# A change to a kernel

A Trainium2 kernel in raw Bass. Each change is traced through the code before it is run; then its result is given, and at the end why.

## The inputs

From the reference program:

~~~python
D_MODEL = 1024
BATCH = 1
SEQ = 1024
DEPTH = 1
HEAD_DIM = 64
FOX_HEADS = 8
FOX_WIDTH = FOX_HEADS * HEAD_DIM
MLSTM_HEADS = 8
MLSTM_QK_DIM = 32
MLSTM_V_DIM = 64
MLSTM_QK_WIDTH = MLSTM_HEADS * MLSTM_QK_DIM
MLSTM_V_WIDTH = MLSTM_HEADS * MLSTM_V_DIM
MIX_WIDTH = FOX_WIDTH + MLSTM_V_WIDTH
CONV_WIDTH = 4
FOX_BLOCK = 128
MLSTM_CHUNK = 64
SPLIT_WIDTHS = (FOX_WIDTH, FOX_WIDTH, FOX_WIDTH, FOX_HEADS,
                MLSTM_QK_WIDTH, MLSTM_QK_WIDTH, MLSTM_V_WIDTH,
                MLSTM_HEADS, MLSTM_HEADS, MLSTM_V_WIDTH)
IN_PROJ_WIDTH = sum(SPLIT_WIDTHS)
N_EXPERTS = 32
TOP_K = 4
D_EXPERT = D_MODEL
SWIGLU_ALPHA = 1.702
SWIGLU_LIMIT = 7.0
MOE_BLOCK = 128
NORM_EPS = 1e-5
kernel_name = "hymba_fox_mlstm_moe_layer"
_drawn_inputs = setup_inputs
def setup_inputs(seed: int = 0) -> dict:
    key = jax.random.key(seed)
    ks = jax.random.split(key, 20)
    n = jax.random.normal
    L = DEPTH
    return {
        "x": n(ks[0], (BATCH, SEQ, D_MODEL), jnp.float32),
        "attn_norm_w": 1.0 + 0.02 * n(ks[1], (L, D_MODEL), jnp.float32),
        "w_in": n(ks[2], (L, D_MODEL, IN_PROJ_WIDTH), jnp.float32) * D_MODEL ** -0.5,
        "fox_f_bias": 3.0 + 0.5 * n(ks[3], (L, FOX_HEADS), jnp.float32),
        "fox_q_norm_w": 1.0 + 0.02 * n(ks[4], (L, HEAD_DIM), jnp.float32),
        "fox_k_norm_w": 1.0 + 0.02 * n(ks[5], (L, HEAD_DIM), jnp.float32),
        "fox_out_norm_w": 1.0 + 0.02 * n(ks[6], (L, FOX_WIDTH), jnp.float32),
        "mlstm_conv_w": 0.5 * n(ks[7], (L, CONV_WIDTH, 2 * MLSTM_QK_WIDTH), jnp.float32),
        "mlstm_i_bias": 0.1 * n(ks[8], (L, MLSTM_HEADS), jnp.float32),
        "mlstm_f_bias": 3.0 + 0.5 * n(ks[9], (L, MLSTM_HEADS), jnp.float32),
        "mlstm_out_norm_w": 1.0 + 0.02 * n(ks[10], (L, MLSTM_V_WIDTH), jnp.float32),
        "w_out": n(ks[11], (L, MIX_WIDTH, D_MODEL), jnp.float32) * MIX_WIDTH ** -0.5,
        "moe_norm_w": 1.0 + 0.02 * n(ks[12], (L, D_MODEL), jnp.float32),
        "router_w": n(ks[13], (L, D_MODEL, N_EXPERTS), jnp.float32) * D_MODEL ** -0.5,
        "router_b": 0.01 * n(ks[14], (L, N_EXPERTS), jnp.float32),
        "expert_w_gate_up": n(ks[15], (L, N_EXPERTS, D_MODEL, 2 * D_EXPERT), jnp.float32) * D_MODEL ** -0.5,
        "expert_b_gate_up": 0.01 * n(ks[16], (L, N_EXPERTS, 2 * D_EXPERT), jnp.float32),
        "expert_w_down": n(ks[17], (L, N_EXPERTS, D_EXPERT, D_MODEL), jnp.float32) * D_EXPERT ** -0.5,
        "expert_b_down": 0.01 * n(ks[18], (L, N_EXPERTS, D_MODEL), jnp.float32),
    }
def setup_inputs(seed=0):
    import zlib
    import numpy as np
    out = dict(_drawn_inputs(seed))
    spreads = {}
    factors = {'mlstm_i_bias': 8.0, 'expert_b_gate_up': 8.0, 'expert_b_down': 8.0}
    for name, (base, spread) in spreads.items():
        noise = np.random.default_rng([zlib.crc32(name.encode()), seed]).standard_normal(out[name].shape)
        drawn = base * np.exp(spread * noise) if base else spread * noise
        out[name] = __import__('jax').numpy.asarray(drawn.astype(out[name].dtype))
    for name, factor in factors.items():
        out[name] = (out[name] * factor).astype(out[name].dtype)
    return out
~~~

## The kernel

This version passes the check below. Parts that the changes do not touch are left out, as marked.

~~~python
import math
import concourse.bass as bass
from concourse import mybir
P = 128
D = 1024
S = 1024
TT = S // P
KT = D // P
H = 8
HD = 64
QK = 32
AUG = HD + 2
SC = 2 * HD
VA = HD + 1
NE = 32
TOPK = 4
CH = 512
# ... lines 18 to 22 left out
UN = 64
NW = 3 * UN
SBMAX = S * TOPK // UN + NE
SLOTS = (SBMAX + 2) * UN
SSB = S * TOPK // NW + NE
NCH = 6
GU = 4
HC = CH // 2
C_FQ, C_FK, C_FV, C_FF, C_MQ, C_MV, C_MI, C_MF, C_MO = 0, 512, 1024, 1536, 1544, 2056, 2568, 2576, 2584
def layer_kernel(nc, A, out):
# ... lines 33 to 41 left out
    class Region:
        def __init__(self, at, size):
            self.at, self.end = at, at + size
        def take(self, name, shape, dt=f32):
# ... lines 46 to 48 left out
            t = nc.alloc_sbuf_tensor_at(name, shape, dt, offset=self.at)
            self.at += (n + 63) // 64 * 64
            assert self.at <= self.end, name
# ... lines 52 to 68 left out
    A_CONST = ext.at
    ones = ext.take("ones", [P, P])
    before = ext.take("before", [P, P])
# ... lines 72 to 77 left out
    A_TR = ext.at
    TR = ext.take("TR", [P, TT, P])
    E0 = ext.at
# ... lines 81 to 105 left out
    R = r1c.take("R", [P, S])
# ... lines 107 to 148 left out
    dY = dram("dY", [SLOTS, D])
# ... lines 150 to 228 left out
    def stage12():
# ... lines 230 to 262 left out
        with nc.Block() as block:
            @block.sync
            def _(sp):
# ... lines 266 to 289 left out
                def piece(t, s):
# ... lines 291 to 307 left out
                    elif t < TT:
# ... lines 309 to 779 left out
            def _(pe):
# ... lines 781 to 840 left out
                def piece(t, s):
# ... lines 842 to 851 left out
                    elif t < TT:
# ... lines 853 to 906 left out
    hots = Region(r3e.at, 4 * KB).take("hots", [P, H, P])
# ... lines 908 to 979 left out
    idxall = ext.take("idxall", [P, SBMAX + 2, 2], u32)
    tab = ext.take("tab", [1, SSB + 1, 3], i32)
# ... lines 982 to 985 left out
    E1 = ext.at
# ... lines 987 to 992 left out
    NUM = SBMAX + 4
# ... lines 994 to 997 left out
    iotaR = r5.take("iotaR", [P, UN])
# ... lines 999 to 1023 left out
    oneR = r5w.take("oneR", [P, 2, TOPK, UN])
    tokR = r5w.take("tokR", [P, 2, TOPK, UN], f32r)
# ... lines 1026 to 1041 left out
    r6e = Region(ext.at, 16 * KB)
    yb = r6e.take("yb", [P, 2, CH])
    yl = r6e.take("yl", [P, 2, CH])
    xg = r6e.take("xg", [P, 2, D])
    btT = Region(ext.at + 16 * KB, 2 * KB).take("btT", [P, 2, 2 * GU, NE])
    r6f = Region(ext.at + 16 * KB + 2304, nc.sbuf_usable_end - ext.at - 16 * KB - 2304)
# ... lines 1048 to 1050 left out
    sg = r6t.take("sg", [P, GU * NW])
    icur = r6f.take("icur", [P, 2], u32)
    bcur = r6f.take("bcur", [P, 2, 2 * GU])
# ... lines 1054 to 1061 left out
    def load_half(sp, c, e, hf):
        for g in range(2):
            ks = slice(hf * HK + 2 * g, hf * HK + 2 * g + 2)
            if c < GU:
                at = (c % 2) * D + (c // 2) * CH
                src = w_gu[bass.ds(e, 1), :, ks, at:at + CH]
            else:
                src = w_dn[bass.ds(e, 1), :, ks, (c - GU) * CH:(c - GU + 1) * CH]
# ... lines 1070 to 1084 left out
    def height(h):
        return P if h == 0 else UN
    def gather(pool, h):
        if h == 0:
            pool.indirect_dma_start(xg[:, 0], None, dH2, bass.IndirectOffsetOnAxis(ap=icur[:, 0:1], axis=0)).then_inc(s_xg[0], 16)
        else:
            pool.indirect_dma_start(xg[:, 1, 0:CH], None, dH2half, bass.IndirectOffsetOnAxis(ap=icur[:, 1:2], axis=0)).then_inc(s_xg[1], 16)
    HI, LO = (slice(0, P), slice(P, NW)), (slice(NW + UN, 2 * NW), slice(NW, NW + UN))
# ... lines 1093 to 1112 left out
    def stage3():
# ... lines 1114 to 1126 left out
        s_wb, s_rw, s_xr, s_st = s4("wb"), s4("rw"), [s4("x0"), s4("x1")], [s4("st0"), s4("st1")]
# ... lines 1128 to 1139 left out
        def on_sync(sp):
# ... lines 1141 to 1162 left out
            for b in range(S * TOPK // P, SLOTS // P):
                if b == S * TOPK // P:
                    sp.wait_ge(s_zero, 1)
                sp.dma_start(dY[b * P:(b + 1) * P, :].rearrange("p (a c) -> p a c", a=4), bc(zeros[:].unsqueeze(1), [P, 4, 2 * P])).then_inc(s_filled, 16)
# ... lines 1167 to 1178 left out
            for t in range(TT + 1):
# ... lines 1180 to 1191 left out
                if t >= 1:
                    sp.wait_ge(s_x1, 2 * t)
                    sp.dma_start(dX1[tok(t - 1), :], x1[:, (t - 1) % 2]).then_inc(s_st[(t - 1) % 2], 16)
# ... lines 1195 to 1200 left out
            for i in range(2):
                sp.wait_ge(s_st[i], 16 * HT)
                sp.wait_ge(s_sh[i], 16 * HT)
        def on_gpsimd(pool):
# ... lines 1205 to 1208 left out
            for at in (MROW, MROW + H):
                link(pool.affine_select(out=hots[:], in_=hots[:], compare_op=ALU.not_equal, fill=1.0,
                                        base=-at, pattern=[[-1, H], [0, P]], channel_multiplier=1))
# ... lines 1212 to 1253 left out
            pool.iota(iotaR[:], pattern=[[1, UN]], base=0, channel_multiplier=0, allow_small_or_imprecise_dtypes=True)
# ... lines 1255 to 1275 left out
            for i in range(2):
                pool.wait_ge(s_st[i], 16 * HT)
# ... lines 1278 to 1290 left out
        def on_scalar(act):
# ... lines 1292 to 1402 left out
            act.activation(idxall[0:UN, :, 0], ps[7][0:UN, 0:SBMAX + 2], ACT.Copy).then_inc(s_ix, 1)
            act.activation(idxall[UN:P, :, 0], ps[7][0:UN, 1:SBMAX + 3], ACT.Copy).then_inc(s_ix, 1)
            act.activation(idxall[0:UN, :, 1], ps[7][0:UN, 2:SBMAX + 4], ACT.Copy, scale=2.0).then_inc(s_ix, 1)
            act.activation(idxall[UN:P, :, 1], ps[7][0:UN, 2:SBMAX + 4], ACT.Identity, scale=2.0, bias=onec[0:UN, 0:1]).then_inc(s_ix, 1)
# ... lines 1407 to 1410 left out
        def on_vector(dve):
# ... lines 1412 to 1491 left out
            def residual(t, c):
# ... lines 1493 to 1495 left out
                if c == 0 and t >= 2:
                    dve.wait_ge(s_st[t % 2], 16 * (t // 2))
# ... lines 1498 to 1519 left out
            for t in range(TT):
# ... lines 1521 to 1528 left out
                if t in (3, 4):
                    dve.wait_ge(s_bt, 2)
                    at = 32 if t == 3 else 96
                    rows = slice(at, at + NE)
# ... lines 1533 to 1547 left out
            link(dve.tensor_scalar(nb[:], totals, 1.0 / UN, (UN - 1.0) / (2 * UN), ALU.mult, ALU.add))
# ... lines 1549 to 1552 left out
            link(dve.scalar_tensor_tensor(out=rank[:], in0=bc(bs[:].unsqueeze(1), [P, TT, NE]), scalar=float(UN), in1=ps[6][:, 0:TT * NE].rearrange("p (t e) -> p t e", e=NE), op0=ALU.mult, op1=ALU.add))
            link(dve.tensor_tensor(prod[:].rearrange("p (t k) e -> p t k e", k=TOPK), sel[:].rearrange("p (t k) e -> p t k e", k=TOPK), bc(rank[:].unsqueeze(2), [P, TT, TOPK, NE]), ALU.mult))
            link(dve.tensor_reduce(posf[:], prod[:], X, ALU.add))
            link(dve.tensor_scalar(posu[:], posf[:], 1.0 / UN, -(UN - 1.0) / (2 * UN), ALU.mult, ALU.add))
            link(dve.tensor_scalar(posu[:], posu[:], MAGIC, None, ALU.add))
            link(dve.tensor_scalar(posu[:], posu[:], -MAGIC, None, ALU.add))
            link(dve.scalar_tensor_tensor(out=posr[:], in0=posu[:], scalar=-float(UN), in1=posf[:], op0=ALU.mult, op1=ALU.add))
            for t in range(TT):
# ... lines 1561 to 1563 left out
                dve.tensor_tensor(oneR[:, t % 2], bc(iotaR[:].unsqueeze(1), [P, TOPK, UN]), bc(posr[:, ks].unsqueeze(2), [P, TOPK, UN]), ALU.is_equal).then_inc(s_one_r, 1)
# ... lines 1565 to 1586 left out
            dve.tensor_scalar(entf[:, 1:2], entf[:, 1:2], float(SBMAX - 1), None, ALU.min).then_inc(s_tab, 1)
# ... lines 1588 to 1593 left out
            dve.tensor_copy(tab[:].rearrange("a s j -> a j s"), ps[3][0:1, 0:3 * UN].rearrange("a (j s) -> a j s", j=3)[:, :, 0:SSB + 1]).then_inc(s_blocks, 1)
# ... lines 1595 to 1598 left out
        def on_tensor(pe):
# ... lines 1600 to 1616 left out
            def maxima_of_group(g):
# ... lines 1618 to 1621 left out
                for b in range(2):
# ... lines 1623 to 1625 left out
                    for i in range(per):
# ... lines 1627 to 1629 left out
                        for at, to in (((0, t * P), (t * P, w)) if t else ((0, w),)):
                            last = pe.matmul(o[:, i * w + at:i * w + to], QA[0:MROW, 0, head, tok(t)], KA[0:MROW, head, at:to], start=False, stop=i == per - 1 and to == w)
# ... lines 1632 to 1774 left out
            router(TT - 1)
            pe.wait_ge(s_bt, 1)
            for g in range(2):
                for i in range(2 * GU):
                    a, j = i // 4, i % 4
                    rows, at = slice(64 * a, 64 * a + NE), g * CH + j * P
                    last = pe.transpose(ps[a][:, (4 * g + i % 4) * NE:(4 * g + i % 4 + 1) * NE], braw[rows, at:at + P], ident[rows, rows])
            last.then_inc(s_bT, 1)
            pe.wait_ge(s_on, 1)
            for t in range(TT - 1):
                later_tiles(t)
            pe.matmul(ps[6][:, 0:NE], beforeR[:], selS[:, 0], start=False, stop=False)
            pe.matmul(ps[6][:, NE:(TT - 1) * NE], beforeR[:], selS[:, 1:TT - 1].rearrange("p t e -> p (t e)"), start=False, stop=False)
            later_tiles(TT - 1)
            pe.matmul(ps[6][:, (TT - 1) * NE:TT * NE], beforeR[:], selS[:, TT - 1], start=False, stop=True).then_inc(s_rank, 1)
            for t in range(TT):
                pe.wait_ge(s_tok_r, t + 1)
                pe.wait_ge(s_one_u, t + 1)
                for k in range(TOPK):
                    last = pe.matmul(ps[7][0:UN, 0:NUM], tokR[:, t % 2, k], oneU[:, t % 2, k], start=t == 0 and k == 0, stop=t == TT - 1 and k == TOPK - 1)
                last.then_inc(s_list, 1)
            pe.wait_ge(s_diag, 1)
            pe.matmul(ps[2][:, 0:SSB + 1], ones[:], diag[:], start=True, stop=True).then_inc(s_exp, 1)
            pe.wait_ge(s_tab, 1)
            for j in range(3):
                last = pe.matmul(ps[3][0:1, j * UN:j * UN + SSB + 1], entf[:, j:j + 1], ident[:, 0:SSB + 1], start=True, stop=True)
            last.then_inc(s_tb, 1)
            pe.wait_ge(s_ix, 4)
            for h in range(2):
                pe.wait_ge(s_xg[h], 16)
                tokens(pe, h)
        return on_sync, on_gpsimd, on_scalar, on_vector, on_tensor
    YR = 4
    r7 = Region(A_X, 128 * KB)
    yk = r7.take("yk", [P, YR, TOPK, D])
    acc = r7.take("acc", [P, TT, D])
    G3 = r7.take("G3", [P, TT, 3 * NE], f32r)
    GT = r7.take("GT", [P, S], f32r)
    bdr = r7.take("bdr", [P, D])
    bd3 = r7.take("bd3", [P, D], f32r)
    gdiag = r7.take("gdiag", [P, TT, P])
    def stage6():
        def s6(n):
            return sem("s6_" + n)
        s_mm, s_ea, s_up = s6("mm"), s6("evict_act"), s6("up")
        s_waited = s6("waited")
        held.extend([s_xT, s_xhi, s_x, s_blocks])
        s_a, s_aT, s_ahi, s_act = s6("a"), s6("aT"), s6("ahi"), s6("act")
        s_sg, s_clip = s6("sg"), s6("clip")
        s_ecur, s_hot, s_bcur, s_bu = s6("expert_now"), s6("hot"), s6("bias_now"), s6("bias_used")
        s_st, s_y0, s_warm = [s6("st0"), s6("st1")], s6("y0"), s6("warm")
        held.extend([*s_raw[0], *s_raw[1], *s_raw[2], s_hi, s_w, s_ic, *s_xg])
        s_yl = s6("left_rows")
        G2, N2, GN, N4 = 2 * GU, 2 * NCH, 4 * GU, 4 * NCH
        def s7(n):
            return sem("s7_" + n)
        s_x1, s_picked, s_sum, s_sent = [s7("x0"), s7("x1")], [[s7(f"y{i}{k}") for k in range(TOPK)] for i in range(YR)], s7("acc"), s7("out")
        s_gd = s7("gates_diagonal")
        s_bd, s_bhi, s_blo, s_g3, s_gT, s_gt, s_yb, s_xb = s7("bias"), s7("bias_hi"), s7("bias_lo"), s7("gates3"), s7("gates_turned"), s7("gates_kept"), s7("y_bias"), s7("x_bias")
        HI_ALL, LEFT = slice(0, NW), slice(P, 2 * P)
        yfold = lo2[0:UN]
        def pick(n):
            return n // 8, n % 8 // 4, n % 4
        def superblocks(eng, narrow, wide):
            eng.wait_ge(s_blocks, 2)
            n = eng.value_load(nblk[0:1, 0:1], min_val=1, max_val=SSB)
            with eng.Fori(0, SSB) as s:
                with eng.If(s < n):
                    two = eng.value_load(tab[0:1, bass.ds(s, 1), 2:3], min_val=0, max_val=1)
                    with eng.If(two > 0):
                        wide(s)
                    with eng.Else():
                        narrow(s)
                with eng.Else():
                    eng.nop()
            return n
        def on_sync(sp):
            def wait(s_, value):
                sp.wait_ge(s_, value)
                sp.sem_inc(s_waited, 1)
# ... lines 1855 to 1886 stand in the diff
            load(sp, 4, 0)
            sp.wait_ge(s_w, 5)
            load_half(sp, 5, 0, 0)
            sp.wait_ge(s_y0, 1)
            for j in range(2):
                sp.dma_start(dY[0:P, j * CH:(j + 1) * CH], yb[:, j]).then_inc(s_st[j], 16)
            n = superblocks(sp, narrow, wide)
            for t in range(TT):
                sp.wait_ge(s_xb, t + 1)
                sp.dma_start(out2[tok(t), :], acc[:, t]).then_inc(s_sent, 16)
            sp.wait_ge(s_sent, 16 * TT)
            for i in range(3):
                for hf in range(2):
                    wait(s_raw[i][hf], n * 64 + (64 if i < 2 or hf == 0 else 32))
        def on_gpsimd(pool):
            def wait(s_, value):
                pool.wait_ge(s_, value)
                pool.sem_inc(s_waited, 1)
            def columns(e):
                pool.tensor_copy(bcur[:], btT[:, :, :, bass.ds(e, 1)].rearrange("p g i a -> p g (i a)")).then_inc(s_bcur, 1)
            def biases(at, e, count):
                columns(e)
                pool.tensor_copy(ecur[:], expert[:, at]).then_inc(s_ecur, 1)
                wait(s_ecur, count)
                pool.tensor_scalar(hot_e[:], bc(rowkey[:].unsqueeze(2), [P, 2, P]), ecur[:, 0:1], None, ALU.is_equal).then_inc(s_hot, 1)
            def begin(s):
                fb = pool.value_load(tab[0:1, bass.ds(s + 1, 1), 1:2], min_val=0, max_val=SBMAX - 1)
                en = pool.value_load(tab[0:1, bass.ds(s + 1, 1), 0:1], min_val=0, max_val=NE - 1)
                wait(s_xT, s * 2 + 2)
                wait(s_xg[1], s * 16 + 16)
                pool.tensor_copy(icur[:], idxall[:, bass.ds(fb, 1)].rearrange("p u a -> p (u a)")).then_inc(s_ic, 1)
                wait(s_ic, s + 2)
                for h in range(2):
                    gather(pool, h)
                return en
            def narrow(s):
                en = begin(s)
                wait(s_bu, s + 1)
                biases(bass.ds(s + 1, 1), en, s + 2)
            def wide(s):
                en = begin(s)
                for i in range(G2):
                    at = (i % 2) * HC
                    wait(s_up, s * GN + (8 * (i // 4) + 4 + i % 4 + 1))
                    wait(s_a, s * G2 + (2 + max(0, i - 1)))
                    pool.tensor_scalar(u1[:, at:at + NW], zz[:, i % 2], LIMIT + 1.0, 1.0 - LIMIT, ALU.min, ALU.max).then_inc(s_clip, 1)
                wait(s_bu, s + 1)
                biases(bass.ds(s + 1, 1), en, s + 2)
            pool.sem_inc(s_hot, 1)
            pool.sem_inc(s_ecur, 1)
            columns(0)
            n = superblocks(pool, narrow, wide)
            wait(s_xg[0], n * 16 + 16)
            wait(s_xg[1], n * 16 + 16)
            def residual(t):
                pool.dma_start(acc[:, t], dX1[tok(t), :]).then_inc(s_x1[t % 2], 16)
            wait(s_hi, n * N2 + 6)
            wait(s_w, n * N2 + 5)
            for g in range(3):
                pool.dma_start(bdr[NE * g:NE * g + NE], b_dn).then_inc(s_bd, 16)
            residual(0)
            residual(1)
            for i in range(2):
                wait(s_st[i], n * 32 + 16)
            for t in range(TT):
                if t >= YR:
                    pool.wait_ge(s_sum, (TOPK - 1) * (t - YR + 1))
                    pool.wait_ge(s_yb, t - YR + 1)
                for k in range(TOPK):
                    pool.indirect_dma_start(yk[:, t % YR, k], None, dY, bass.IndirectOffsetOnAxis(ap=pos[:, t * TOPK + k:t * TOPK + k + 1], axis=0)).then_inc(s_picked[t % YR][k], 16)
                if t + 2 < TT:
                    pool.wait_ge(s_x1[t % 2], 16 * (t // 2 + 1))
                    residual(t + 2)
        def on_scalar(act):
            def act_hi(s, a):
                act.wait_ge(s_aT, s * G2 + (a + 1) * 4)
                act.activation(A2[:, 4 * a:4 * a + 4, HI[0]], ps[4 + a].rearrange("p (k c) -> p k c", k=4), ACT.Copy, scale=1.0 / ALPHA).then_inc(s_ahi, 4)
            def block_hi(s, i):
                act.wait_ge(s_a, s * G2 + (2 + i + 1))
                act.activation(A2[:, i, HI_ALL], qa[:, (i % 2) * HC:(i % 2) * HC + NW], ACT.Copy, scale=1.0 / ALPHA).then_inc(s_ahi, 1)
            def begin(s):
                act.wait_ge(s_warm, s + 1)
                act.activation(warm[:], onec[:], ACT.Silu).then_inc(s_warm, 1)
            def round_half(s, c, hf):
                if hf == 0:
                    act.wait_ge(s_mm, s * N4 + (4 * c + 4))
                act.wait_ge(s_raw[c % 3][hf], s * 64 + 32 * ((c + 3) // 3 + 1))
                split_hi(act, c % 3, hf)
            def round_next(s, c, late=None):
                round_half(s, c, 0)
# ... lines 1977 to 1984 stand in the diff
                        tokens_hi(act, c - GU, s * 2 + (c - GU + 3))
                    act.wait_ge(s_mm, s * N4 + (4 * c + 4))
                    if c < GU and c % 2 == 0:
                        act.wait_ge(s_a, s * G2 + (2 + 2 * c))
                        act.activation(sg[:, 0:CH], ps[0], ACT.Silu, scale=ALPHA).then_inc(s_ea, 8)
                    if c >= GU:
                        act.wait_ge(s_st[c % 2], s * 32 + 16)
                        act.activation(yb[:, c % 2], ps[2 * (c % 2)], ACT.Copy).then_inc(s_ea, 4)
                    if c == 2:
# ... lines 1994 to 1999 stand in the diff
                a, g, j = pick(n)
                if g == 1:
                    block_hi(s, 4 * a + j)
                    return
                act.wait_ge(s_up, s * GN + (n + 1))
# ... lines 2005 to 2010 stand in the diff
                    a, g, j = pick(n)
                    i, at = 4 * a + j, (n % 2) * NW
                    act.wait_ge(s_mm, s * N4 + (n + 1))
                    if n >= 2:
                        act.wait_ge(s_up, s * GN + (n - 1))
                    act.activation(lo2[:, at:at + NW], ps[n % 4][:, NW:2 * NW], ACT.Identity, bias=bcur[:, g, i:i + 1]).then_inc(s_ea, 1)
                    if n >= 1:
                        passed_on(s, n - 1)
                    if j == 1 and n > 4:
                        round_half(s, n // 4 - 1, 1)
                    if j == 3 and n < GN - 1:
                        round_half(s, n // 4, 0)
                passed_on(s, GN - 1)
                round_next(s, GU - 1)
                for c in range(GU, NCH):
                    tokens_hi(act, c - GU, s * 2 + (c - GU + 3))
                    act.wait_ge(s_mm, s * N4 + (4 * c + 2))
                    act.wait_ge(s_st[c % 2], s * 32 + 16)
                    act.activation(yb[:, c % 2], ps[2 * (c % 2)], ACT.Copy).then_inc(s_ea, 2)
# ... lines 2030 to 2036 stand in the diff
            act.wait_ge(s_w, n * N2 + 5)
            for t in range(TT):
                act.activation(gdiag[:, t], ident[:], ACT.Copy, scale=g4[:, t, 0:1]).then_inc(s_gd, 1)
            act.wait_ge(s_bd, 48)
            act.activation(bd3[0:3 * NE], bdr[0:3 * NE], ACT.Copy).then_inc(s_bhi, 1)
            act.wait_ge(s_gT, 1)
            act.activation(GT[0:3 * NE], pair(3, S)[0:3 * NE], ACT.Copy).then_inc(s_gt, 1)
        def on_vector(dve):
            def act_lo(s, a):
                dve.wait_ge(s_ahi, s * G2 + (a + 1) * 4)
                dve.scalar_tensor_tensor(out=A2[:, 4 * a:4 * a + 4, LO[0]], in0=ps[4 + a].rearrange("p (k c) -> p k c", k=4), scalar=1.0 / ALPHA,
                                         in1=A2[:, 4 * a:4 * a + 4, HI[0]].bitcast(f32), op0=ALU.mult, op1=ALU.subtract).then_inc(s_act, 4)
            def block_lo(s, i):
                dve.wait_ge(s_ahi, s * G2 + (i + 1))
                for h in range(2):
                    last = dve.scalar_tensor_tensor(out=A2[:, i, LO[h]], in0=qa[:, (i % 2) * HC:(i % 2) * HC + NW][:, HI[h]], scalar=1.0 / ALPHA,
                                                    in1=A2[:, i, HI[h]].bitcast(f32), op0=ALU.mult, op1=ALU.subtract)
                last.then_inc(s_act, 1)
            def second_half(s, c):
                split_lo(dve, (c + 2) % 3, 1, s * N2 + (2 * (c + 2) + 2))
            def first_half(s, c):
                split_lo(dve, c % 3, 0, s * N2 + (2 * (c + 3) + 1))
            def narrow(s):
                dve.sem_inc(s_clip, G2)
                dve.wait_ge(s_yl, s * 2 + 2)
                dve.sem_inc(s_yl, 2)
                for c in range(NCH):
                    if c >= GU:
                        tokens_lo(dve, c - GU, s * 2 + (c - GU + 3))
                    if c == GU - 1:
                        act_lo(s, 0)
                    if c < GU and c % 2 == 1:
                        dve.wait_ge(s_mm, s * N4 + (4 * c + 4))
                        dve.wait_ge(s_a, s * G2 + (2 * c))
                        dve.tensor_scalar(u1[:], ps[2], LIMIT + 1.0, 1.0 - LIMIT, ALU.min, ALU.max).then_inc(s_up, 8)
                        dve.wait_ge(s_up, s * GN + (4 * c + 4))
                        dve.wait_ge(s_ea, s * N4 + (4 * c + 12))
                        dve.scalar_tensor_tensor(out=qa[:], in0=sg[:, 0:CH], scalar=TOP, in1=u1[:], op0=ALU.min, op1=ALU.mult).then_inc(s_a, 4)
                    second_half(s, c)
                    if c == GU - 1:
                        act_lo(s, 1)
                    first_half(s, c)
            def wide(s):
                for n in range(GN):
                    a, g, j = pick(n)
                    i, at = 4 * a + j, (n % 2) * NW
                    dve.wait_ge(s_ea, s * N4 + (n + 9))
                    if n >= 2 and pick(n - 2)[1] == 0:
                        dve.wait_ge(s_sg, s * G2 + (4 * pick(n - 2)[0] + pick(n - 2)[2] + 1))
                    dve.tensor_tensor(zz[:, n % 2, HI[0]], ps[n % 4][:, HI[0]], lo2[:, at + UN:at + NW], ALU.add)
                    dve.tensor_tensor(zz[:, n % 2, HI[1]], ps[n % 4][:, HI[1]], lo2[:, at:at + UN], ALU.add).then_inc(s_up, 1)
                    if n == 8:
                        block_lo(s, 3)
                    if g == 1:
                        if j >= 1:
                            block_lo(s, i - 1)
                        dve.wait_ge(s_clip, s * G2 + (i + 1))
                        dve.wait_ge(s_sg, s * G2 + (i + 1))
                        dve.scalar_tensor_tensor(out=qa[:, (i % 2) * HC:(i % 2) * HC + NW], in0=sg[:, j * NW:(j + 1) * NW], scalar=TOP, in1=u1[:, (i % 2) * HC:(i % 2) * HC + NW], op0=ALU.min, op1=ALU.mult).then_inc(s_a, 1)
                    if j == 0 and n >= 4:
                        first_half(s, n // 4 - 1)
                    if j == 2 and n < GN - 4:
                        second_half(s, n // 4)
                block_lo(s, G2 - 1)
                second_half(s, GU - 1)
                first_half(s, GU - 1)
                for c in range(GU, NCH):
                    tokens_lo(dve, c - GU, s * 2 + (c - GU + 3))
                    second_half(s, c)
                    dve.wait_ge(s_ea, s * N4 + (4 * c + 12))
                    dve.wait_ge(s_st[c % 2], s * 32 + 16)
                    dve.tensor_tensor(yl[0:UN, c % 2], ps[2 * (c % 2) + 1][0:UN], yfold, ALU.add).then_inc(s_yl, 1)
                    first_half(s, c)
            dve.sem_inc(s_a, 2)
            dve.sem_inc(s_ea, 8)
            dve.sem_inc(s_act, 2)
            dve.sem_inc(s_yl, 2)
            split_lo(dve, 1, 0, 3)
            split_lo(dve, 1, 1, 4)
            split_lo(dve, 2, 0, 5)
            dve.memset(yb[:], 0.0).then_inc(s_y0, 1)
# ... lines 2118 to 2135 left out
        def on_tensor(pe):
# ... lines 2137 to 2141 left out
            def product(s, o, c, left, ks):
                for k in ks:
                    if k % HK == 0:
                        pe.wait_ge(s_w, s * N2 + (2 * c + 1 + k // HK))
                    last = mm3(pe, o, left[:, k, HI[0]], left[:, k, LO[0]], VH[:, c % 3, k], VL[:, c % 3, k], c >= GU and k == 0, k == KT - 1)
# ... lines 2147 to 2160 left out
            def begin(s):
                pe.wait_ge(s_x, s * 2 + 2)
                pe.wait_ge(s_hot, s + 1)
            def narrow(s):
                begin(s)
                for c in range(NCH):
                    if c == NCH - 1:
                        next_tokens(1, s)
                    pe.wait_ge(s_ea, s * N4 + (4 * c + 4))
                    if c in (GU - 1, NCH - 1):
                        pe.wait_ge(s_up, s * GN + 4 * (c - 1))
                    o = ps[2 * (c % 2)]
                    if c < GU:
                        biased = bias_in(o, c)
                        if c == GU - 1:
# ... lines 2176 to 2179 left out
                    elif c == GU:
# ... lines 2181 to 2189 left out
            def wide(s):
                begin(s)
                for n in range(GN):
                    a, g, j = pick(n)
                    c, o = n // 4, ps[n % 4]
                    if n in (0, 2):
                        pe.wait_ge(s_ea, s * N4 + (2 * n + 4))
                        pe.wait_ge(s_yl, s * 2 + (n // 2 + 1))
# ... lines 2198 to 2212 left out
                for c in range(GU, NCH):
                    next_tokens(c - GU, s)
                    pe.wait_ge(s_up, s * GN + (2 * (c - GU) + 14))
                    o = ps[2 * (c % 2)]
                    if c == GU:
# ... lines 2218 to 2289 left out
~~~

## The check

Each version is built for the chip and then run in the instruction-level simulator with its race detector on. The run must end, and the outputs must be finite and agree with the reference within bounds. A version can fail by a data race, a semaphore race, a deadlock, NaN or inf, wrong values, a read of memory that it has not written, or a refusal by the build. The simulator fills memory that was never written with NaN and refuses most reads of bytes that still belong to an earlier tile. The race detector takes semaphore waits and drains, with what follows from them, as order. Queue order serves between TensorE's matmuls and transposes, except in the row-tile case below; on another engine it does not order a compute instruction's write after an earlier compute instruction's read, whatever the distance. It also counts as data races, when nothing orders them, two engines on one PSUM bank and 32-partition quadrant, reads included; two matmuls from different row tiles of one tiling mode into one bank and quadrant; and two Pool instructions in which different Q7 cores both read or both write the same 16 partitions, the cores being counted from each operand's start partition. A wait on an engine's compute instruction covers its earlier compute instructions. Most reads of SBUF or PSUM bytes last written under another tensor's name are refused, padding included.

## Change 1, to the kernel above

~~~diff
--- before.py
+++ after.py
@@ -1855,32 +1855,19 @@
             def begin(s):
                 e = sp.value_load(tab[0:1, bass.ds(s, 1), 0:1], min_val=0, max_val=NE - 1)
                 en = sp.value_load(tab[0:1, bass.ds(s + 1, 1), 0:1], min_val=0, max_val=NE - 1)
-                fb = sp.value_load(tab[0:1, bass.ds(s, 1), 1:2], min_val=0, max_val=SBMAX - 1)
-                return e, en, fb
+                return e, en
             def narrow(s):
-                e, en, fb = begin(s)
+                e, en = begin(s)
                 for c in range(NCH):
                     wait(s_w, s * N2 + (2 * (c + 2) + 2))
                     load_half(sp, (c + 5) % NCH, e if c == 0 else en, 1)
-                    if c >= GU:
-                        wait(s_ea, s * N4 + (4 * c + 12))
-                        for q in range(2):
-                            at = (c - GU) * CH + q * HC
-                            sp.dma_start(dY[bass.ds(fb * UN, P), at:at + HC], yb[:, c % 2, q * HC:(q + 1) * HC]).then_inc(s_st[c % 2], 16)
                     wait(s_w, s * N2 + (2 * (c + 3) + 1))
                     load_half(sp, c, en, 0)
             def wide(s):
-                e, en, fb = begin(s)
+                e, en = begin(s)
                 for c in range(NCH):
                     wait(s_w, s * N2 + (2 * (c + 2) + 2))
                     load_half(sp, (c + 5) % NCH, e if c == 0 else en, 1)
-                    if c >= GU:
-                        for h in range(2):
-                            if h == 0:
-                                wait(s_ea, s * N4 + (4 * c + 10))
-                            else:
-                                wait(s_yl, s * 2 + (c - GU + 3))
-                            sp.dma_start(dY[bass.ds(fb * UN + h * P, height(h)), (c - GU) * CH:(c - GU + 1) * CH], (yb[:, c % 2], yl[0:UN, c % 2])[h]).then_inc(s_st[c % 2], 16)
                     wait(s_w, s * N2 + (2 * (c + 3) + 1))
                     load_half(sp, c, en, 0)
             sp.wait_ge(s_w, 4)
@@ -1977,8 +1964,17 @@
                 if late is not None:
                     late()
                 round_half(s, c, 1)
+            def first_row(s):
+                return act.value_load(tab[0:1, bass.ds(s, 1), 1:2], min_val=0, max_val=SBMAX - 1)
+            def send(fb, s, c):
+                act.wait_ge(s_ea, s * N4 + (4 * c + 12))
+                act.dma_start(dY[bass.ds(fb * UN, P), (c - GU) * CH:(c - GU + 1) * CH], yb[:, c % 2]).then_inc(s_st[c % 2], 16)
+            def send_left(fb, s, c):
+                act.wait_ge(s_yl, s * 2 + (c - GU + 3))
+                act.dma_start(dY[bass.ds(fb * UN + P, UN), (c - GU) * CH:(c - GU + 1) * CH], yl[0:UN, c % 2]).then_inc(s_st[c % 2], 16)
             def narrow(s):
                 begin(s)
+                fb = first_row(s)
                 act.sem_inc(s_sg, G2)
                 for c in range(NCH):
                     if c >= GU:
@@ -1994,6 +1990,8 @@
                         act_hi(s, 0)
                     if c == GU - 1:
                         round_next(s, c, lambda: act_hi(s, 1))
+                    elif c >= GU:
+                        round_next(s, c, lambda: send(fb, s, c))
                     else:
                         round_next(s, c)
             def passed_on(s, n):
@@ -2005,6 +2003,7 @@
                 act.activation(sg[:, j * NW:(j + 1) * NW], zz[:, n % 2], ACT.Silu, scale=ALPHA).then_inc(s_sg, 1)
             def wide(s):
                 begin(s)
+                fb = first_row(s)
                 act.wait_ge(s_bcur, s + 1)
                 act.wait_ge(s_yl, s * 2 + 2)
                 for n in range(GN):
@@ -2030,7 +2029,10 @@
                     act.wait_ge(s_mm, s * N4 + (4 * c + 4))
                     act.wait_ge(s_yl, s * 2 + (c - GU + 2))
                     act.activation(yfold, ps[2 * (c % 2) + 1][UN:2 * UN], ACT.Copy).then_inc(s_ea, 2)
-                    round_next(s, c)
+                    round_half(s, c, 0)
+                    act.dma_start(dY[bass.ds(fb * UN, P), (c - GU) * CH:(c - GU + 1) * CH], yb[:, c % 2]).then_inc(s_st[c % 2], 16)
+                    send_left(fb, s, c)
+                    round_half(s, c, 1)
             act.activation(warm[:], onec[:], ACT.Silu).then_inc(s_warm, 1)
             n = superblocks(act, narrow, wide)
             act.wait_ge(s_hi, n * N2 + 6)
~~~

### Trace

1. Hunks in order.
- Sync `begin`: drops `fb` and its value_load of column 1 of `tab`.
- Sync `narrow`: drops the wait on `s_ea` and two dY stores per c in {4,5}, each adding 16 to `s_st[c % 2]`.
- Sync `wide`: drops the waits on `s_ea` (4c+10) and `s_yl`, and two stores of 16 each.
- Scalar: adds `first_row`, `send` (waits `s_ea`, one store of 128 x 512 from `yb`, +16) and `send_left` (waits `s_yl`, one store of 64 rows from `yl`, +16).
- Scalar `narrow`: loads `fb`; for c >= GU, calls `send` between the two rounding halves.
- Scalar `wide`: loads `fb`; `round_next` becomes half 0, an inline `yb` store (+16), `send_left` (+16), half 1.

2. Addresses and shapes. The old narrow stores covered columns (c-4)·512 + q·256 for q = 0, 1, from `yb[:, c % 2, q*HC:(q+1)*HC]`. The new one covers the same 512 columns in one transfer, [128, 512] on both sides. Wide keeps rows fb·64 to fb·64+127 from `yb`, and the next 64 from `yl[0:UN, c % 2]`. With fb at most SBMAX-1, the last row touched is below (SBMAX+2)·64 = SLOTS. A plain fp32 copy from the ACT queue is legal: the Trainium skill, in its DMA page, assigns plain transfers to SP or ACT. Nothing is out of range.

3. Does the scalar engine read `tab` after it is written? `superblocks` waits `s_blocks` >= 2 on each engine before the loop. `first_row` runs inside that loop on `tab`'s column 1, written by the vector `tensor_copy` that increments `s_blocks`. Scalar already reads column 2 of the same row under this wait, so the new read is covered.

4. Waits that left sync. Sync no longer increments `s_waited` for the removed waits; no printed line waits on that semaphore. The next question is whether the final sync or Pool waits depended on the removed ones. Sync's end waits on `s_xb`, `s_sent` and `s_raw`, and Pool's end waits on `s_st`. That last one needs a count.

5. Count of `s_st[0]` and `s_st[1]`. Before the loop, sync does `sp.dma_start(dY[0:P, ...], yb[:, j]).then_inc(s_st[j], 16)`: each is 16. Scalar waits `act.wait_ge(s_st[c % 2], s * 32 + 16)` before writing `yb[:, c % 2]`, in both narrow and wide; Pool ends with `wait(s_st[i], n * 32 + 16)`. So every superblock must add 32 to each semaphore.
- Old narrow: q = 0, 1, so 2·16 = 32 per c. It fits.
- Old wide: h = 0, 1, so 32. It fits.
- New wide: inline store 16 plus `send_left` 16, so 32. It fits.
- New narrow: `send` is one `dma_start` with `.then_inc(s_st[c % 2], 16)`. For c = 4 that is `s_st[0]` +16, and for c = 5 `s_st[1]` +16. It is 16 short.

6. Does anything else supply the missing 16 in narrow? `round_next(s, c, late)` calls `late()` once, between `round_half(s, c, 0)` and `round_half(s, c, 1)`. Scalar narrow's only manual increment is `act.sem_inc(s_sg, G2)`. Vector narrow increments `s_clip` and `s_yl` by hand, never `s_st`. Sync narrow now holds only `load_half`. Some tensor narrow lines are left out, but they are unchanged, and with the old 32 from the stores the count already matched the waits' 32 per superblock. No supply is visible.

7. Narrow run by hand. Take superblock 0 as narrow. At c = 4 the wait is 16 and is met; `yb` is written; `send` waits `s_ea` >= 28. The start value is 8, sg at c = 0 and 2 adds 8 each (24), and the yb copy adds 4 (28): met. `s_st[0]` reaches 32. Superblock 1, c = 4, asks 1·32+16 = 48 while 32 is the most there can be. Scalar stops; vector, tensor and sync then stop behind its missing roundings. If a middle superblock s is the first narrow one, the total after it is s·32+32, and the next asks s·32+48. If only the last is narrow, Pool's `n * 32 + 16` is not reached.

8. Do narrow superblocks occur? 1024·4 picks over 32 experts average 128 rows. `NW` is 192, and narrow handles up to 128 rows. A mean of exactly 128 with random routing leaves many experts at or below 128, so narrow superblocks are certain in practice.

9. New wide code, RAW on `yb`. Scalar issues `act.activation(yb[:, c % 2], ...).then_inc(s_ea, 2)`, then waits `s_mm` and `s_yl` (c-GU+2, an earlier round), writes `yfold`, runs `round_half(s, c, 0)` (waits on `s_mm` and `s_raw`) and starts the DMA on `yb`. No printed wait on `s_ea` stands before it, unlike `send`. `send_left`'s `s_yl` wait would cover it through vector's wait of 4c+12 on `s_ea`, but comes after the store. The skill's PSUM page says the sequencer waits only for dispatch of earlier engine instructions, not completion. So the `yb` store is unordered after its writer, unless `split_hi`, whose body is left out, waits on something later. This is a likely race, met in the first wide superblock.

10. The `yl` store: `send_left` waits `s_yl` >= 2s+(c-GU+3). At s = 0, c = 4 that is 3: 2 preset plus vector's first add. It is ordered. Vector's next write of `yl` waits on `s_st`, whose 32 includes both stores.

11. Ranking. The semaphore shortfall in narrow holds on every schedule and stops scalar in the superblock after the first narrow one. The `yb` race in wide comes earlier only if superblock 0 is wide; after a narrow superblock 0, scalar stalls on `s_st[0]` before it reaches any wide store. Expert 0's row count decides this and is not visible. The certain fault ranks first: the forecast is a hang, with a data race on `yb` as the alternative.

Verdict before the run: it deadlocks (chance of passing: 2 in 100).

### Result

The version failed with a data race.

~~~text
RaceCondition: Single-core race (core 0)
READ(yb_194) without proper synchronization with prior op WRITE(yb_194) which is Activation instruction #541, but this READ is only synchronized with Activation instructions through #537. The current op is SDMA packets on HWDGE queue of Activation (qActDynamicHW) engines 0,1,2,3,4,5,6,7,8,9,10,11,12,13,14,15 (#0 on engine 0).
Prior Instruction I-5751 : ACT Activation out=[dt.float32@yb_194_set:[[1024, 128], [1, 512]]] in=[dt.float32@banks0_1_set:[[1024, 128], [1, 512]], 0, 1, 0] func=ActivationFunctionType.Copy  update:S[s6_evict_act]+=2
Current Instruction I-5766 : ACT DMACopy out=[dt.float32@dY_set:R[Activation_tmp_5764][[1024, 128], [1, 512]], R64[Activation_bcreg1_lo:Activation_bcreg1_hi]] in=[dt.float32@yb_194_set:[[1024, 128], [1, 512]], R64[Activation_bcreg1_lo:Activation_bcreg1_hi]] queue=qActDynamicHW mode=Copy oob_is_err=True cce_op=AluOpType.bypass single_packet=False ant_dge_precooked=True  update:S[s6_st0]+=16
~~~

## Trying a fix

Step 9 found it: Activation #541 writes `yb` with +2 on `s6_evict_act`, while the wide DMACopy is synchronized only through #537. Step 9's store needs `send`'s wait on `s_ea`. Steps 5 and 7 name a second fault, 16 missing on `s_st` in narrow, mended here too.

~~~diff
--- before.py
+++ after.py
@@ -1967,7 +1967,10 @@
             def first_row(s):
                 return act.value_load(tab[0:1, bass.ds(s, 1), 1:2], min_val=0, max_val=SBMAX - 1)
-            def send(fb, s, c):
+            def send(fb, s, c, parts):
                 act.wait_ge(s_ea, s * N4 + (4 * c + 12))
-                act.dma_start(dY[bass.ds(fb * UN, P), (c - GU) * CH:(c - GU + 1) * CH], yb[:, c % 2]).then_inc(s_st[c % 2], 16)
+                w = CH // parts
+                for q in range(parts):
+                    at = (c - GU) * CH + q * w
+                    act.dma_start(dY[bass.ds(fb * UN, P), at:at + w], yb[:, c % 2, q * w:(q + 1) * w]).then_inc(s_st[c % 2], 16)
             def send_left(fb, s, c):
                 act.wait_ge(s_yl, s * 2 + (c - GU + 3))
@@ -1992,5 +1995,5 @@
                         round_next(s, c, lambda: act_hi(s, 1))
                     elif c >= GU:
-                        round_next(s, c, lambda: send(fb, s, c))
+                        round_next(s, c, lambda: send(fb, s, c, 2))
                     else:
                         round_next(s, c)
@@ -2031,5 +2034,5 @@
                     act.activation(yfold, ps[2 * (c % 2) + 1][UN:2 * UN], ACT.Copy).then_inc(s_ea, 2)
                     round_half(s, c, 0)
-                    act.dma_start(dY[bass.ds(fb * UN, P), (c - GU) * CH:(c - GU + 1) * CH], yb[:, c % 2]).then_inc(s_st[c % 2], 16)
+                    send(fb, s, c, 1)
                     send_left(fb, s, c)
                     round_half(s, c, 1)
~~~

In wide, `s_ea` reaches 28 and 32 after `yfold` at c = 4 and 5, which is 4c + 12, so the wait covers the `yb` write and cannot outrun its supply. Narrow now adds 2·16 and wide 16 + 16, so both fit `s * 32 + 16`. The remaining risk is the order of the scalar queue's stores after the `dY` fills, whose waits are left out, and `send_left` holding up the second rounding half. Chance of passing: 86 in 100.

The patched version passed the check.

The pass confirms that the two mends together satisfy the check; neither mend was tested alone, the hang was never run, and the patched version was not run on a chip. It cures the race. The wait at 4c + 12 also covers the `yfold` copy, where 4c + 10 placed before the store would do. It gives up narrow's single store per c.

## Why change 1 failed

The deciding rule is in the Trainium skill's PSUM page: the sequencer waits for dispatch of earlier engine instructions, not for their completion. Its DMA page puts semaphore waits on the issuing sequencer. Before the change, sync's wait on `s_ea` at 4c+10 protected the wide store. A chip could send stale `yb` without it, though the intervening work may often hide this (not run).

The trace in hindsight. Step 11 went wrong: "The certain fault ranks first". Step 9 had the reported pair, but left room for an ordering wait inside the left-out `split_hi`. Step 1 listed the stores' removed waits without saying that 4c+10 was what ordered the wide `yb` store, and step 4, on the waits that left sync, did not note it either.

The ranking gave too little weight to when each fault is met. The narrow shortfall stops scalar only in a later superblock, whereas the first wide store races at once. Step 11 said that expert 0's row count decides. Step 8's mean of 128 rows leaves wide about as plausible as narrow there, so the confidence in a hang had no basis. By step 11's own remark, scalar reaches no wide store after a narrow superblock 0, so the message implies that superblock 0 was wide (an inference).

Steps 5 to 7 recount correctly: 16 + 32s + 16 = 32s+32 against a later wait of 32s+48. That hang was not run, and the patched version supplies the missing 16. Step 10 holds.

To carry over. When a DMA moves to the queue of the engine that writes its source, look for something before the DMA that covers that write: a semaphore wait on the write's own increment or on that of a later compute instruction of that engine, a wait on another engine that itself waited for the write, or a drain. Issue order does not give completion. Where two faults are found, ask which one the first loop trip can already meet.
